# A change to a kernel

A Trainium2 kernel in Tile. Each change is traced through the code before it is run; then its result is given, and at the end why.

## The inputs

From the reference program:

~~~python
D_MODEL = 1024
BATCH = 1
SEQ = 512
DEPTH = 2
GRID_W = 64
CTX_LEN = 256
HEAD_DIM = 64
ROPE_BASE = 10000.0
NEG_INF = -1e30
EPS = 1e-6
POOL_WINDOWS = (2, 4, 8, 16)
POOL_GROUPS = 4
POOL_GROUP_DIM = 64
POOL_W = POOL_GROUPS * POOL_GROUP_DIM
NA_HEADS = 4
NA_ROWS = 8
NA_COLS = 16
NA_W = NA_HEADS * HEAD_DIM
SWA_HEADS = 4
SWA_KV_HEADS = 2
SWA_WINDOW = 128
SWA_BLOCK = 128
MLA_HEADS = 4
MLA_Q_RANK = 256
MLA_KV_RANK = 128
MLA_NOPE = 64
MLA_ROPE = 32
MLA_V = 64
MLA_Q_BLOCK = 128
MLA_SCALE = (MLA_NOPE + MLA_ROPE) ** -0.5
N_BRANCH = 4
BRANCH_W = 256
FFN_HIDDEN = -(-8 * D_MODEL // (3 * 256)) * 256
OFF_NA_K = 0
OFF_NA_V = OFF_NA_K + NA_W
OFF_SWA_K = OFF_NA_V + NA_W
OFF_SWA_V = OFF_SWA_K + SWA_KV_HEADS * HEAD_DIM
OFF_MLA_CKV = OFF_SWA_V + SWA_KV_HEADS * HEAD_DIM
OFF_MLA_KR = OFF_MLA_CKV + MLA_KV_RANK
KV_COLS = OFF_MLA_KR + MLA_ROPE
OFF_NA_Q = KV_COLS
OFF_SWA_Q = OFF_NA_Q + NA_W
OFF_MLA_CQ = OFF_SWA_Q + SWA_HEADS * HEAD_DIM
F32 = jnp.float32
def setup_inputs(seed: int = 0) -> dict:
    key = jax.random.key(seed)
    ks = jax.random.split(key, 24)
    D = D_MODEL
    L = DEPTH
    def nrm(k, shape, s):
        return jax.random.normal(k, shape, F32) * s
    return {
        "x": nrm(ks[0], (BATCH, SEQ, D), 1.0),
        "c": nrm(ks[1], (BATCH, D), 1.0),
        "ctx": nrm(ks[2], (BATCH, CTX_LEN, D), 1.0),
        "c_ctx": nrm(ks[3], (D,), 1.0),
        "ada_w": nrm(ks[4], (L, D, 6 * D), D ** -0.5),
        "ada_b": nrm(ks[5], (L, 6 * D), 0.01),
        "norm1_g": 1.0 + nrm(ks[6], (L, D), 0.1),
        "norm2_g": 1.0 + nrm(ks[7], (L, D), 0.1),
        "w_in": nrm(ks[8], (L, D, IN_COLS), D ** -0.5),
        "pool_w": nrm(ks[9], (L, POOL_GROUPS, POOL_GROUP_DIM, POOL_GROUP_DIM), POOL_GROUP_DIM ** -0.5),
        "pool_scale": 1.0 + nrm(ks[10], (L, POOL_W), 0.1),
        "na_rpb": nrm(ks[11], (L, NA_HEADS, 2 * NA_ROWS - 1, 2 * NA_COLS - 1), 0.1),
        "swa_sink": nrm(ks[12], (L, SWA_HEADS), 0.5),
        "mla_q_norm": 1.0 + nrm(ks[13], (L, MLA_Q_RANK), 0.1),
        "mla_kv_norm": 1.0 + nrm(ks[14], (L, MLA_KV_RANK), 0.1),
        "mla_w_uq": nrm(ks[15], (L, MLA_Q_RANK, MLA_HEADS * (MLA_NOPE + MLA_ROPE)), MLA_Q_RANK ** -0.5),
        "mla_w_uk": nrm(ks[16], (L, MLA_KV_RANK, MLA_HEADS, MLA_NOPE), MLA_KV_RANK ** -0.5),
        "mla_w_uv": nrm(ks[17], (L, MLA_KV_RANK, MLA_HEADS, MLA_V), MLA_KV_RANK ** -0.5),
        "w_branch": nrm(ks[18], (L, N_BRANCH, BRANCH_W, D), BRANCH_W ** -0.5),
        "w_out": nrm(ks[19], (L, D, D), D ** -0.5),
        "ffn_w1": nrm(ks[20], (L, D, FFN_HIDDEN), D ** -0.5),
        "ffn_w3": nrm(ks[21], (L, D, FFN_HIDDEN), D ** -0.5),
        "ffn_w2": nrm(ks[22], (L, FFN_HIDDEN, D), FFN_HIDDEN ** -0.5),
        "final_norm_g": 1.0 + nrm(ks[23], (D,), 0.1),
    }
def setup_inputs(seed=0):
    import zlib
    import numpy as np
    out = dict(_drawn_inputs(seed))
    spreads = {}
    factors = {'ada_b': 2.736, 'na_rpb': 8.0, 'swa_sink': 8.0, 'mla_q_norm': 8.0, 'mla_kv_norm': 3.281}
    for name, (base, spread) in spreads.items():
        noise = np.random.default_rng([zlib.crc32(name.encode()), seed]).standard_normal(out[name].shape)
        drawn = base * np.exp(spread * noise) if base else spread * noise
        out[name] = jnp.asarray(drawn.astype(out[name].dtype))
    for name, factor in factors.items():
        out[name] = (out[name] * factor).astype(out[name].dtype)
    return out
~~~

## The kernel

This version passes the check below. Parts that the changes do not touch are left out, as marked.

~~~python
from collections import deque
from contextlib import ExitStack
import numpy as np
import concourse.bass as bass
import concourse.tile as tile
from concourse import mybir
from concourse.masks import make_identity
from concourse._compat import with_exitstack
F32 = mybir.dt.float32
F32R = mybir.dt.float32r
I32 = mybir.dt.int32
AF = mybir.ActivationFunctionType
# ... lines 13 to 16 left out
D = 1024
NX = 512
NC_ = 256
NT = NX + NC_
KD = D // 128
# ... lines 22 to 24 left out
GRID_W = 64
PADW = 47
MLA_SCALE = 96 ** -0.5
EPS = 1e-6
O_NA_K, O_NA_V, O_SWA_K, O_SWA_V, O_CKV, O_KR = 0, 256, 512, 640, 768, 896
O_NA_Q, O_SWA_Q, O_CQ, O_POOL, O_GATE = 928, 1184, 1440, 1696, 1952
PL = (0, NX)
PC = (NX, NT)
class Stream:
    def __init__(self):
        self.jobs, self.gen, self.job, self.late = deque(), None, None, []
    def add(self, run, load=None):
        job = {"run": run, "load": load, "w": None, "done": False}
        self.jobs.append(job)
        return job
# ... lines 40 to 42 left out
    def defer(self, us, fn, key=None):
        self.late.append([us, fn, key])
    def need(self, *keys):
        while any(e[2] in keys for e in self.late):
            e = next(e for e in self.late if e[2] in keys)
            self.late.remove(e)
            e[1]()
# ... lines 50 to 71 left out
    def until(self, job, late=True):
        while not job["done"]:
            self.step()
        if late:
            self.flush()
# ... lines 77 to 90 left out
def kernel_body(ctx: ExitStack, tc: tile.TileContext, a: dict, out: bass.AP):
    nc = tc.nc
    cp = ctx.enter_context(tc.tile_pool(name="cp", bufs=1))
    hp = ctx.enter_context(tc.tile_pool(name="hp", bufs=1))
    xp = ctx.enter_context(tc.tile_pool(name="xp", bufs=1))
    wp = ctx.enter_context(tc.tile_pool(name="wp", bufs=1))
    rp = ctx.enter_context(tc.tile_pool(name="rp", bufs=1))
    tp = ctx.enter_context(tc.tile_pool(name="tp", bufs=1))
    pp = ctx.enter_context(tc.tile_pool(name="pp", bufs=1, space=PSUM))
    dp = ctx.enter_context(tc.tile_pool(name="dp", bufs=1, space=DRAM))
    ctx.enter_context(tc.manual_schedule(engines={mybir.EngineType.SP}))
    RBUFS = {"q": 4, "k": 4, "v": 4, "y": 8, "c": 7}
    def big(tag, shape, dtype, name):
        return rp.tile(shape, dtype, tag=tag, name=name, bufs=RBUFS[tag])
    def tmp(shape, dtype, name):
        return tp.tile(shape, dtype, tag="t", name=name, bufs=7)
    def psum(tag, name, n=512):
        return pp.tile([128, 512], F32, tag=tag, name=name, bufs={"mm": 3, "sc": 2, "tr": 2, "pv": 1}[tag])[:, :n]
    def act_copy(o, i, scale=1.0):
        nc.scalar.activation(out=o, in_=i, func=AF.Copy, scale=scale)
    def sub_hi(o, i, hi):
        nc.vector.tensor_tensor(out=o, in0=i, in1=hi.bitcast(F32), op=ALU.subtract)
    def mm3(ps, ah, al, bh, bl, start, stop):
        nc.tensor.matmul(ps, ah, bh, start=start, stop=False)
        nc.tensor.matmul(ps, ah, bl, start=False, stop=False)
        nc.tensor.matmul(ps, al, bh, start=False, stop=stop)
    def split_w(raw, shape, name, tiles=None):
        hi, lo = tiles or (wp.tile(shape, F32R, tag="w" + t, name=name + t, bufs=4) for t in ("hi", "lo"))
        act_copy(hi, raw)
        cur["lo"].tensor_tensor(out=lo, in0=raw, in1=hi.bitcast(F32), op=ALU.subtract)
        return hi, lo
    def load_w(src, shape, name, tiles=None):
        raw = wp.tile(shape, F32, tag="wraw", name=name + "r", bufs=3)
        nc.sync.dma_start(raw, src)
        return split_w(raw, shape, name, tiles)
    def slab(w, c0, name, r0=0, kn=KD, keep=None):
        out = []
        for k in range(0, kn, 4):
            n = min(4, kn - k)
            src = w[r0 + 128 * k:r0 + 128 * (k + n), c0:c0 + 128].rearrange("(k p) c -> p k c", p=128)
            tiles = [big(keep, [128, n, 128], F32R, name + t) for t in ("hi", "lo")] if keep else None
# ... lines 132 to 136 left out
    st = Stream()
    cur = {"side": 0, "lo": nc.gpsimd, "wants": (1.0, 1.5, 1.0, 1.0)}
    def mm_piece(ps, w, h, piece):
        kn = w[-1][2] + w[-1][3]
        s0, s1 = piece
        for hi, lo, k0, n in w:
            for j in range(n):
                hh, hl = h[k0 + j]
                mm3(ps, hi[:, j, :], lo[:, j, :], hh[:, s0:s1], hl[:, s0:s1], k0 + j == 0, k0 + j == kn - 1)
            ada_run(cur["side"])
            yield n * 3 * (s1 - s0) / 2400
    def feat_job(w, c0, name, pieces, post):
        def run(ws):
            for p in pieces:
                ps = psum("mm", "ps_" + name, p[1] - p[0])
                yield from mm_piece(ps, ws, cur["h"], p)
                post(ps, p)
        return st.add(run, lambda: slab(w, c0, name))
    ident = cp.tile([128, 128], F32, name="ident")
    make_identity(nc, ident)
# ... lines 157 to 187 stand in the diff
        ps = psum("sc", "ps_c", 16)
# ... lines 189 to 226 stand in the diff
            yield
            if k == KD - 1:
                row = tmp([4, 512], F32, "adar")
                act_copy(row, ps[0:4, :])
                yield
                ps2 = psum("tr", "ps_adat", 16)
                for j in range(4):
# ... lines 234 to 241 stand in the diff
            if next(ada, 0) == 0:
                return
    def newton(src, n, mean):
        v, y, t = (cp.tile([128, 8], F32, tag=f"nw{c}", name=f"nw{c}", bufs=2)[:, :n] for c in "vyt")
        V = nc.vector
        V.tensor_scalar(out=v, in0=src, scalar1=mean, scalar2=EPS, op0=ALU.mult, op1=ALU.add)
        V.tensor_scalar(out=t.bitcast(I32), in0=v.bitcast(I32), scalar1=1, scalar2=None, op0=ALU.logical_shift_right)
        V.tensor_scalar(out=y.bitcast(I32), in0=t.bitcast(I32), scalar1=-1, scalar2=0x5F3759DF, op0=ALU.mult, op1=ALU.add)
        for _ in range(3):
            V.scalar_tensor_tensor(out=t, in0=y, scalar=-0.5, in1=v, op0=ALU.mult, op1=ALU.mult)
            V.tensor_tensor(out=t, in0=t, in1=y, op=ALU.mult)
            V.scalar_tensor_tensor(out=y, in0=t, scalar=1.5, in1=y, op0=ALU.add, op1=ALU.mult)
        return y
    def square_add(acc, src, first):
        if first:
            nc.scalar.activation(out=acc, in_=src, func=AF.Square)
        else:
            sq = tmp([128, src.shape[1]], F32, "nsq")
# ... lines 260 to 263 left out
        ps = psum("tr", "ps_ssq", 2 * nt)
# ... lines 265 to 272 left out
        ps = psum("sc", "ps_rstd", n)
        nc.tensor.matmul(ps, ones, dg, start=True, stop=True)
        return ps
    class Norm:
# ... lines 277 to 287 left out
        def apply(self, piece):
            s0, s1 = piece
            n, cond = s1 - s0, 0 if s0 < NX else 1
            rstd = rstd_rows(self.dg[piece], n)
            for k in range(KD):
                sh, sc = (mods[self.l][:, b + k, cond:cond + 1] for b in self.b)
                t = tmp([128, n], F32, "nh")
                nc.vector.scalar_tensor_tensor(out=t, in0=cur["x"][k][:, s0:s1], scalar=sc, in1=rstd, op0=ALU.mult, op1=ALU.mult)
                hh, hl = (t_[:, s0:s1] for t_ in cur["h"][k])
                nc.scalar.activation(out=hh, in_=t, func=AF.Identity, bias=sh)
                nc.vector.scalar_tensor_tensor(out=hl, in0=t, scalar=sh, in1=hh.bitcast(F32), op0=ALU.add, op1=ALU.subtract)
    def new_h():
        return [(hp.tile([128, NT], F32R, name=f"hh{k}", tag=f"hh{k}"), hp.tile([128, NT], F32R, name=f"hl{k}", tag=f"hl{k}"))
                for k in range(KD)]
    def new_x(name, n):
        return [xp.tile([128, n], F32, name=f"{name}{k}", tag=f"x{k}") for k in range(KD)]
    def x_half(t, j):
        rows = a["x"][0, 128 * t:128 * t + 128] if t < 4 else a["ctx"][0, 128 * (t - 4):128 * (t - 3)]
        return rows[:, 512 * j:512 * j + 512]
    def transposed(tiles, k, piece, name):
        s0, s1 = piece
        ps = psum("mm", name, s1 - s0)
# ... lines 310 to 336 stand in the diff
    for t in range(6):
# ... lines 338 to 367 stand in the diff
        w_in = a["w_in"][l]
        pieces = (PL,) if last else (PL, PC)
        split = ((0, 256), (256, 512)) if last else (PL, PC)
        TQ = NX if last else NT
# ... lines 372 to 378 stand in the diff
        def tm_jobs():
            ps = []
            def load(k):
                raw = wp.tile([128, 416], F32, tag="wraw", name="tmr", bufs=3)
                for o, c0, n in ((0, O_NA_V, 256), (256, O_SWA_V, 128), (384, O_KR, 32)):
                    nc.sync.dma_start(raw[:, o:o + n], w_in[128 * k:128 * k + 128, c0:c0 + n])
# ... lines 385 to 391 stand in the diff
                    mm3(ps[t], hh[:, c], hl[:, c], w[0], w[1], k == 0, k == KD - 1)
                yield 18 * 416 / 2400
                if k == KD - 1:
                    for t in range(6):
                        v = tmp([128, 416], F32, "tmv")
# ... lines 397 to 405 stand in the diff
            def halves():
                for e in range(2):
                    v = big("v", [128, 6, 128], F32R, "v")
                    act_copy(v[:, :, 0:64], raw[:, :, e, :])
                    sub_hi(v[:, :, 64:128], raw[:, :, e, :], v[:, :, 0:64])
                    vs.append(v)
            def load():
                src_fn(raw.rearrange("p t h d -> p t (h d)"))
                st.defer(6.0, halves, key)
            st.defer(wait, load, key)
            return vs
        def na_v(pr, wait):
            def src(flat):
                lat = vst[0:NX, 128 * pr:128 * pr + 128].rearrange("(r c) d -> c r d", c=GRID_W)
                for i in range(3):
                    nc.scalar.dma_start(flat[:, i, :], lat[8 + 16 * i:24 + 16 * i])
                nc.scalar.dma_start(flat[0:64, 3, :], lat[0:8])
                nc.scalar.dma_start(flat[64:128, 3, :], lat[56:64])
                nc.scalar.dma_start(flat[:, 4:6, :], vst[NX:NT, 128 * pr:128 * pr + 128].rearrange("(t p) d -> p t d", p=128))
            return load_v(src, wait, f"nav{pr}")
        def swa_v():
            return load_v(lambda flat: nc.scalar.dma_start(flat, vst[:, 256:384].rearrange("(t p) d -> p t d", p=128)), 0.0, "swv")
        def pool_job(i, ys):
# ... lines 429 to 434 stand in the diff
                        nc.sync.dma_start(wr[64 * g:64 * g + 64, 64 * g:64 * g + 64], a["pool_w"][l, 2 * i + g])
                    w_.extend(cp.tile([128, 128], F32R, tag="pw" + t, name="pw" + t) for t in "hl")
                    act_copy(w_[0], wr)
                    sub_hi(w_[1], wr, w_[0])
                return w_
            def post(ps, piece):
                s0, s1 = piece
                n = s1 - s0
                if s0 == 0:
                    y.extend(pair("y", TQ, "yp"))
                    ys.append(y)
                b0 = big("v", [128, 528], F32, "pb")
                nc.vector.memset(b0[:, 0:8], 0.0)
                nc.vector.memset(b0[:, n + 8:n + 16], 0.0)
                act_copy(b0[:, 8:n + 8], ps)
                prev, lo, hi, both = b0, 1, n + 16, (1, 3)[i]
                for j in range((2, 4)[i]):
                    dst = big("k", [128, 528], F32, "pb")
                    rows = slice(0, 128) if j < both else slice(64, 128)
                    if j == 0:
                        x0, x1 = prev[:, 0:hi - 1], prev[:, 1:hi]
                    else:
                        q = 1 << (j - 1)
                        lo, hi = lo + q, hi - q
                        x0, x1 = prev[rows, lo - q:hi - q], prev[rows, lo + q:hi + q]
                    nc.vector.tensor_tensor(out=dst[rows, lo:hi], in0=x0, in1=x1, op=ALU.add)
                    if j >= both:
                        nc.vector.tensor_copy(dst[0:64, 8:n + 8], prev[0:64, 8:n + 8])
                    prev = dst
                m = big("v", [128, n], F32, "pm")
                u = b0[:, 8:n + 8]
                nc.vector.scalar_tensor_tensor(out=m, in0=prev[:, 8:n + 8], scalar=pedge[:, i, 16:17], in1=u, op0=ALU.mult, op1=ALU.subtract)
                for e, c0 in ((0, 0), (8, n - 8)):
                    c = slice(c0, c0 + 8)
                    nc.vector.tensor_tensor(out=m[:, c], in0=prev[:, c0 + 8:c0 + 16], in1=pedge[:, i, e:e + 8], op=ALU.mult)
                    nc.vector.tensor_tensor(out=m[:, c], in0=m[:, c], in1=u[:, c], op=ALU.subtract)
                mhi, mlo = y[0][:, s0:s1], y[1][:, s0:s1]
                def halves():
# ... lines 473 to 486 stand in the diff
                return (slab(w_in, O_GATE + D * i + 128 * m, "gate"),
# ... lines 488 to 494 stand in the diff
                    merged[m] = xp.tile([128, TQ], F32, tag=f"x{m}", name="mg")
                if i == 3:
                    mh[m] = pair("qkvc"[m // 2], TQ, "mh")
                for s0, s1 in pieces:
                    n = s1 - s0
                    pg = psum("mm", "ps_gate", n)
                    yield from mm_piece(pg, w[0], cur["h"], (s0, s1))
                    py = psum("mm", "ps_y", n)
                    for k in range(2):
                        mm3(py, w[1][0][:, k, :], w[1][1][:, k, :], y[k][0][:, s0:s1], y[k][1][:, s0:s1], k == 0, k == 1)
                    t = tmp([128, n], F32, "gt")
                    nc.scalar.activation(out=t, in_=pg, func=AF.Tanh, scale=0.5)
# ... lines 507 to 517 left out
        def stat(name):
            return cp.tile([128, 1], F32, tag=name, name=name, bufs=4)
        def p_tile():
            return rp.tile([128, NT], F32, tag="p", name="p", bufs=3)
        def neg(mx, scale=-1.0):
# ... lines 523 to 530 left out
        def attend(heads):
            def turn(ps, ch, res):
                jobs, where = [], []
# ... lines 534 to 538 left out
                for g0 in range(0, len(jobs), 4):
                    grp = jobs[g0:g0 + 4]
                    n = 128 * len(grp)
                    tr = psum("tr", "tr", n)
                    for j, (qi, c0) in enumerate(grp):
                        nc.tensor.transpose(tr[:, 128 * j:128 * j + 128], ps[qi][0][:, c0:c0 + 128], ident)
                    ph, pl = (rp.tile([128, 512], F32R, tag=t, name=t, bufs=3)[:, :n] for t in ("ph", "pl"))
# ... lines 546 to 550 left out
            def product(ch, where, probs, out):
                acc = psum("pv", "pv", 256)
                i, nmm = 0, 2 * len(ch)
                for (v, rows, uses), s in zip(ch, where):
                    q0, nq, c = uses[0][0], len(uses), 128 * (s % 4)
# ... lines 556 to 648 left out
        def na_q_job(pr):
            q = []
            def post(ps, piece):
                if not q:
                    q.extend(new_q())
                split_q(ps, piece, q, True)
            return feat_job(w_in, O_NA_Q + 128 * pr, "naq", pieces, post), q
# ... lines 656 to 670 left out
            def add():
                for v, (j0, nj) in enumerate(((8, 24), (0, 32), (0, 24))):
                    nc.vector.tensor_tensor(out=bt[:, v, :nj, :], in0=raw[:, :, j0:j0 + nj].rearrange("p r j -> p j r"),
                                            in1=nam[:, v, :nj, :], op=ALU.add)
# ... lines 675 to 744 left out
        def swa_heads(g, kd, kl, q, v, y):
            def tile_p(e, b):
                sink = sinkb[:, l, 2 * g + e:2 * g + e + 1]
                b0, b1 = max(b - 1, 0), min(b + 1, 3)
# ... lines 749 to 780 left out
        def slab_uq(pr):
            raw = wp.tile([128, 2, 2, 96], F32, tag="wraw", name="uqr", bufs=3)
# ... lines 783 to 790 left out
        def rope_keys():
            krt = tmp([128, 2, 4, 16], F32, "krt")
            nc.sync.dma_start(krt, a["k_kr"])
            t1, t2 = (tmp([128, 4, 16], F32, "krx") for _ in range(2))
            x1, x2 = kr[:, 0:4, 0:16], kr[:, 0:4, 16:32]
            cs, sn = krt[:, 0], krt[:, 1]
            nc.vector.tensor_tensor(out=t1, in0=x1, in1=sn, op=ALU.mult)
            nc.vector.tensor_tensor(out=t2, in0=x2, in1=sn, op=ALU.mult)
            nc.vector.tensor_tensor(out=x1, in0=x1, in1=cs, op=ALU.mult)
            nc.vector.tensor_tensor(out=x1, in0=x1, in1=t2, op=ALU.subtract)
            nc.vector.tensor_tensor(out=x2, in0=x2, in1=cs, op=ALU.mult)
            nc.vector.tensor_tensor(out=x2, in0=x2, in1=t1, op=ALU.add)
        def rope_rows_job(kt):
            def run(_):
                kt.extend([new_k(2), new_k(2)])
                for s0, s1 in (PL, PC):
                    ps = psum("mm", "ps_kr", s1 - s0)
                    for i in range(s0 // 128, s1 // 128):
                        nc.tensor.transpose(ps[0:32, 128 * i - s0:128 * i - s0 + 128], kr[:, i, :], ident)
                    for e in range(2):
                        act_copy(kt[e][0][64:96, s0:s1], ps[0:32])
                    for e in range(2):
# ... lines 813 to 819 stand in the diff
                    box.extend(dst())
                s0, s1 = piece
                n = s1 - s0
                hi, lo = (t[:, s0:s1] for t in box[i])
                act_copy(hi, ps)
                sub_hi(lo, ps, hi)
                if i == 0:
                    acc_[piece] = tmp([128, n], F32, "nacc")
                acc = acc_[piece]
                square_add(acc, ps, i == 0)
                if i < len(box) - 1:
                    return
                def stats():
                    dg = rstd_diag(acc, n, 1.0 / (128 * len(box)))
                    def rest():
                        rstd = rstd_rows(dg, n)
                        for j, b in enumerate(box):
# ... lines 837 to 843 stand in the diff
                st.defer(2.0, stats)
            jobs = [feat_job(w_in, c0 + 128 * i, name, pieces_, lambda ps, p, i=i: keep(i, ps, p)) for i in range((1, 2)[name == "cq"])]
            return jobs[-1], box
        def mla_q_job(pr, tab, cq):
            qs = []
            def run(wq):
                for e in range(2):
                    q = new_q()
                    qs.append(q)
                    for s0, s1 in pieces:
                        n = s1 - s0
                        ps = psum("mm", "ps_uq", n)
                        for k in range(2):
                            mm3(ps, wq[0][:, k, e, :], wq[1][:, k, e, :], cq[k][0][:, s0:s1], cq[k][1][:, s0:s1], k == 0, k == 1)
                        src = ps[0:96]
                        if s0 == 0:
                            f, t = tmp([128, 512], F32, "qf"), tmp([128, 512], F32, "qt")
                            nc.vector.tensor_tensor(out=f[0:96], in0=ps[0:96], in1=tab[0:96], op=ALU.mult)
                            nc.vector.tensor_tensor(out=t[64:96], in0=ps[96:128], in1=tab[96:128], op=ALU.mult)
                            nc.vector.tensor_tensor(out=f[64:96], in0=f[64:96], in1=t[64:96], op=ALU.add)
                            src = f[0:96]
                        act_copy(q[0][0:96, s0:s1], src)
                        sub_hi(q[1][0:96, s0:s1], src, q[0][0:96, s0:s1])
                        yield 6 * n / 2400
            return st.add(run, lambda: slab_uq(pr)), qs
        def mla_k_job(pr, ck, kt):
            def run(wk):
                for s0, s1 in (PL, PC):
                    ps = psum("mm", "ps_uk", s1 - s0)
                    mm3(ps, wk[0], wk[1], ck[0][:, s0:s1], ck[1][:, s0:s1], True, True)
                    for e in range(2):
                        r = slice(64 * e, 64 * e + 64)
                        act_copy(kt[e][0][0:64, s0:s1], ps[r])
                        sub_hi(kt[e][1][0:64, s0:s1], ps[r], kt[e][0][0:64, s0:s1])
                    yield 3 * (s1 - s0) / 2400
            return st.add(run, lambda: load_w(a["mla_w_uk"][l].rearrange("c h d -> c (h d)")[:, 128 * pr:128 * pr + 128], [128, 128], "uk"))
        def mla_v_job(ck, vs):
            def run(wv):
                vs.extend(big("v", [128, 6, 128], F32R, "v") for _ in range(4))
                for t0 in range(0, 6, 2):
                    ps = psum("mm", "ps_uv").rearrange("p (t c) -> p t c", t=2)
                    for t in range(2):
                        c = slice(128 * (t0 + t), 128 * (t0 + t) + 128)
                        mm3(ps[:, t, :], ck[0][:, c], ck[1][:, c], wv[0], wv[1], True, True)
                    for e in range(4):
                        act_copy(vs[e][:, t0:t0 + 2, 0:64], ps[:, :, 64 * e:64 * e + 64])
                    for e in range(4):
                        sub_hi(vs[e][:, t0:t0 + 2, 64:128], ps[:, :, 64 * e:64 * e + 64], vs[e][:, t0:t0 + 2, 0:64])
                    yield 6 * 256 / 2400
            return st.add(run, lambda: load_w(a["mla_w_uv"][l].rearrange("c h d -> c (h d)"), [128, 256], "uv"))
        def mla_heads(qs, kt, v, y):
# ... lines 895 to 897 left out
            def tile_p(e, b):
# ... lines 899 to 909 left out
                nc.scalar.activation(out=p[:, NX:NT], in_=sx, func=AF.Exp, bias=nm, scale=MLA_SCALE, accum_out=s2)
                nc.vector.tensor_tensor(out=s1, in0=s1, in1=s2, op=ALU.add)
                normalise(p, NT, s1)
# ... lines 913 to 916 left out
            heads = []
            for half in range(2):
                heads += two_heads(y, lambda e: of(e, half), nat_view(256 * half))
            if not last:
                heads += two_heads(y, lambda e: ctx_att(lambda ps, i: qk3(ps, e, NX + 128 * i, NX, NC_), v[e], None, MLA_SCALE), nat_view(NX))
            return heads
        def mix():
# ... lines 924 to 946 stand in the diff
            for m in range(4):
                g = gate_job(0, y_pool, m)
            st.need("bias0", "nav0")
            st.drive(attend(na_heads(k0, q0, v0, bias[0:2], y_na[0])))
            jk, k1 = na_k_job(1)
            tab = [big("c", [128, 512 + 128 * i], F32, "tab") for i in range(2)]
            nc.sync.dma_start(tab[0], a["k_rope"][:, 0, :])
            nc.sync.dma_start(tab[1][:, 0:512], a["k_rope"][:, 1, :])
            nc.sync.dma_start(tab[1][:, 512:640], a["k_swap"])
            tab = [tab[0], tab[1][:, 0:512], tab[1][:, 512:640]]
            vs = swa_v()
# ... lines 958 to 964 stand in the diff
            st.drive(attend(na_heads(k1, q1, v1, bias[2:4], y_na[1])))
# ... lines 966 to 972 stand in the diff
                gate_job(1, y_na, m)
            st.need("swv")
            heads = [h for g, q in enumerate((qs0, qs1)) for h in swa_heads(g, ks[g], ks[2 + g], q, vs[g], y_swa[g])]
            st.drive(attend(heads))
            kt, vm = [], []
            rope_rows_job(kt)
            mtab = big("c", [128, 512], F32, "mtab")
            nc.sync.dma_start(mtab, a["k_mrope"])
            mla_v_job(ck[0], vm)
            gate_job(1, y_na, 6)
            mla_k_job(0, ck[0], kt)
            _, qm = mla_q_job(0, mtab, cq)
            st.until(gate_job(1, y_na, 7))
            y_mla = [pair("y", TQ, "ym") for _ in range(2)]
# ... lines 987 to 990 left out
            _, qm = mla_q_job(1, mtab, cq)
# ... lines 992 to 1039 left out
        def project_jobs(w, name, h_, b, new_norm, first, rest, r0=0, kn=KD):
# ... lines 1041 to 1056 left out
            def run(m, w_):
                late = new_norm and rest and m >= 4
                if late:
                    kept[m] = w_
                yield from go(m, w_, (first,) if late else (first, *rest))
# ... lines 1062 to 1075 left out
        _, nm2 = project_jobs(a["w_out"][l], "wo", mh, 16, lambda: Norm(l, 2, TQ), split[0], split[1:])
# ... lines 1077 to 1084 left out
        def first_ffn_job(g):
            def run(w):
                g.append(pair("q", TQ, "g"))
                for i, p in enumerate(split):
                    ps = []
                    for j in range(2):
                        ps.append(psum("mm", "ps_w13", p[1] - p[0]))
                        yield from mm_piece(ps[j], w[j], cur["h"], p)
                        if i == 0:
                            (nm2[0].stats, nm2[0].apply)[j](split[1])
                    swiglu(g[0], *ps, p)
# ... lines 1096 to 1111 left out
        for part in PARTS:
# ... lines 1113 to 1120 left out
            if end:
                make = (lambda: Norm(1, 0, NX)) if last else (lambda: Norm(1, 1, NT))
            j, nm = project_jobs(a["ffn_w2"][l], "w2", g, 40, make, PL, pieces[1:], 128 * hc0, part)
            hc0 += part
        st.until(j)
        norm = nm[0]
        if not last:
            ada_run(1000)
            cur["side"] = 0
# ... lines 1130 to 1145 stand in the diff
            o = tmp([128, 512], F32, "o")
            ps = psum("mm", "ps_o")
            for k in range(4):
                nc.tensor.transpose(ps[:, 128 * k:128 * k + 128], xs[4 * j + k][:, 128 * t:128 * t + 128], ident)
            nc.vector.tensor_copy(o, ps)
            nc.sync.dma_start(out[0, 128 * t:128 * t + 128, 512 * j:512 * j + 512], o)
_INS = ["x", "c", "ctx", "c_ctx", "ada_w", "ada_b", "norm1_g", "norm2_g", "w_in", "pool_w", "pool_scale", "na_rpb", "swa_sink",
        "mla_q_norm", "mla_kv_norm", "mla_w_uq", "mla_w_uk", "mla_w_uv", "w_branch", "w_out", "ffn_w1", "ffn_w3", "ffn_w2",
        "final_norm_g"]
_OUTS = [((1, 512, 1024), "float32")]
def _angles(n, dim):
# ... lines 1157 to 1159 left out
    row, col = (t // GRID_W).astype(np.float32), (t % GRID_W).astype(np.float32)
    ang = np.concatenate([row[:, None] * inv, col[:, None] * inv], axis=-1).astype(np.float64)
    return np.cos(ang).astype(np.float32), np.sin(ang).astype(np.float32)
def _constants():
# ... lines 1164 to 1173 left out
    cr, sr = _angles(NX, 32)
# ... lines 1175 to 1182 left out
    for v, (blk, first, nj) in enumerate(((0, 0, 24), (1, 8, 32), (3, 40, 24))):
        cq = 16 * blk + c16
        lo = np.clip(cq - 8, 0, 48)
# ... lines 1186 to 1189 left out
    q, kk = np.arange(128)[:, None], np.arange(128)[None]
# ... lines 1191 to 1203 left out
def kernel(**inputs):
# ... lines 1205 to 1215 left out
    for i, (shape, dtype) in enumerate(_OUTS):
        outs.append(nc.dram_tensor(f"out_{i}_dram", shape, mybir.dt.from_np(np.dtype(dtype)), kind="ExternalOutput").ap())
# ... lines 1218 to 1221 left out
~~~

## The check

Each version is built for the chip and then run in the instruction-level simulator with its race detector on. The run must end, and the outputs must be finite and agree with the reference within bounds. A version can fail by a data race, a semaphore race, a deadlock, NaN or inf, wrong values, a read of memory that it has not written, or a refusal by the build. The simulator fills memory that was never written with NaN and refuses most reads of bytes that still belong to an earlier tile. Tile gives a tile its slot at its first write; tiles of one tag take their slots in the order in which the code first writes them, while other ready work may be reordered; a deadlock over slots is found when the kernel is built.

## Change 1, to the kernel above

~~~diff
--- before.py
+++ after.py
@@ -157,31 +157,42 @@
     ones = cp.tile([128, 128], F32, name="ones")
     nc.vector.memset(ones, 1.0)
     swm = cp.tile([128, 384], F32, name="swm")
-    nc.sync.dma_start(swm, a["k_swmask"])
     pedge = cp.tile([128, 2, 17], F32, name="pedge")
-    nc.sync.dma_start(pedge, a["k_pool"])
-    cols, mods = [], []
-    for l in range(2):
-        cols.append(cp.tile([128, 72], F32, name=f"cols{l}"))
-        mods.append(cp.tile([128, 48, 2], F32, name=f"mod{l}"))
     sinkb = cp.tile([128, 2, 4], F32, name="sinkb")
-    nc.sync.dma_start(sinkb, a["swa_sink"].rearrange("(o l) h -> o l h", o=1).broadcast_to([128, 2, 4]))
+    cols = cp.tile([128, 128], F32, name="cols")
+    cols2 = cp.tile([128, 18], F32, name="cols2")
+    mods = [cp.tile([128, 48, 2], F32, name=f"mod{l}") for l in range(2)]
     csp = cp.tile([128, KD, 4], F32R, name="csp")
-    cs32 = cp.tile([128, KD, 2], F32, name="cs32")
-    C_AB, C_N1, C_N2, C_PS, C_QN, C_KV = 0, 48, 56, 64, 66, 68
-    def load_cols(l):
-        rows = tmp([72, 128], F32, "rows")
-        for src, o, n in (("ada_b", C_AB, 48), ("norm1_g", C_N1, 8), ("norm2_g", C_N2, 8), ("pool_scale", C_PS, 2),
-                          ("mla_q_norm", C_QN, 2), ("mla_kv_norm", C_KV, 1)):
-            nc.scalar.dma_start(rows[o:o + n, :], a[src][l].rearrange("(r c) -> r c", c=128))
-        ps = psum("sc", "ps_rows", 69)
-        nc.tensor.transpose(ps, rows[:69, :], ident[:69, :69])
-        nc.vector.tensor_copy(cols[l][:, :69], ps)
-    def silu_c():
+    def c_ada(l, b):
+        return cols[:, 48 * l + b:48 * l + b + 4]
+    def c_norm(which, l, m):
+        c0 = 96 + 16 * which + 8 * l + m
+        return cols[:, c0:c0 + 4]
+    def c_pool(l, i):
+        return cols2[:, 2 * l + i:2 * l + i + 1]
+    def c_rms(l, n, i):
+        c0 = 4 + 2 * l + i if n == 2 else 8 + l
+        return cols2[:, c0:c0 + 1]
+    def rows_of(src):
+        return src.rearrange("l (r c) -> (l r) c", c=128)
+    def load_c():
         cr = tmp([8, 2, 128], F32, "cr")
-        ct = tmp([8, 2, 128], F32, "ct")
         nc.sync.dma_start(cr[:, 0, :], a["c"].rearrange("o (r c) -> (o r) c", c=128))
         nc.sync.dma_start(cr[:, 1, :], a["c_ctx"].rearrange("(r c) -> r c", c=128))
+        return cr
+    def load_rows(parts):
+        rows = tmp([128, 128], F32, "rows")
+        n = 0
+        for src in parts:
+            nc.sync.dma_start(rows[n:n + src.shape[0], :], src)
+            n += src.shape[0]
+        return rows, n
+    def turn_rows(rows, n, dst):
+        ps = psum("sc", "ps_rows", n)
+        nc.tensor.transpose(ps, rows[:n, :], ident[:n, :n])
+        nc.vector.tensor_copy(dst, ps)
+    def silu_c(cr):
+        ct = tmp([8, 2, 128], F32, "ct")
         nc.scalar.activation(out=ct, in_=cr, func=AF.Tanh, scale=0.5)
         nc.vector.scalar_tensor_tensor(out=ct, in0=ct, scalar=1.0, in1=cr, op0=ALU.add, op1=ALU.mult)
         nc.vector.tensor_scalar(out=ct, in0=ct, scalar1=0.5, scalar2=None, op0=ALU.mult)
@@ -189,38 +200,45 @@
         for j in range(2):
             nc.tensor.transpose(ps[:, 8 * j:8 * j + 8], ct[:, j, :], ident[:8, :8])
         src = ps.rearrange("p (j k) -> p k j", j=2)
-        nc.vector.tensor_copy(cs32, src)
         act_copy(csp[:, :, 0:2], src)
         sub_hi(csp[:, :, 2:4], src, csp[:, :, 0:2])
-    def ada_cols(l, b, src):
-        v = mods[l][:, b, :]
-        nc.vector.tensor_scalar(out=v, in0=src, scalar1=cols[l][:, C_AB + b:C_AB + b + 1], scalar2=None, op0=ALU.add)
-        kind, m = divmod(b, KD)
+    def ada_cols(l, b0, src):
+        def wide(v):
+            return v.rearrange("p (b o) -> p b o", o=1).broadcast_to([128, 4, 2])
+        v = mods[l][:, b0:b0 + 4, :]
+        nc.vector.tensor_tensor(out=v, in0=src, in1=wide(c_ada(l, b0)), op=ALU.add)
+        kind, m = divmod(b0, KD)
         if kind in (1, 4):
-            c0 = (C_N1 if kind == 1 else C_N2) + m
-            nc.vector.tensor_scalar(out=v, in0=v, scalar1=1.0, scalar2=cols[l][:, c0:c0 + 1], op0=ALU.add, op1=ALU.mult)
+            nc.vector.scalar_tensor_tensor(out=v, in0=v, scalar=1.0, in1=wide(c_norm(kind // 4, l, m)), op0=ALU.add, op1=ALU.mult)
         elif kind in (2, 5):
             nc.vector.tensor_scalar(out=v, in0=v, scalar1=0.5, scalar2=None, op0=ALU.mult)
+    ada0 = []
+    def ada_w(l, b0, k):
+        return a["ada_w"][l][128 * k:128 * k + 128, 128 * b0:128 * b0 + 512]
     def ada_all():
-        groups = [(0, b) for b in range(16, 48, 4)] + [(1, b) for b in range(0, 48, 4)]
+        groups = [(0, b) for b in (0, 8, 4, 12, *range(16, 48, 4))] + [(1, b) for b in range(0, 48, 4)]
         steps = [(l, b0, k) for l, b0 in groups for k in range(KD)]
         w = {}
         def prepare(i):
             if i >= len(steps):
                 return
             l, b0, k = steps[i]
-            raw = rp.tile([128, 512], F32, tag="p", name="adaraw", bufs=3)
-            nc.sync.dma_start(raw, a["ada_w"][l][128 * k:128 * k + 128, 128 * b0:128 * b0 + 512])
+            if i < len(ada0):
+                raw = ada0[i]
+            else:
+                raw = rp.tile([128, 512], F32, tag="p", name="adaraw", bufs=3)
+                nc.sync.dma_start(raw, ada_w(l, b0, k))
             w[i] = [rp.tile([128, 512], F32R, tag=t, name="ada" + t, bufs=3) for t in ("ph", "pl")]
             act_copy(w[i][0], raw)
-            sub_hi(w[i][1], raw, w[i][0])
+            eng = nc.gpsimd if i < len(ada0) and i % 3 == 1 else nc.vector
+            eng.tensor_tensor(out=w[i][1], in0=raw, in1=w[i][0].bitcast(F32), op=ALU.subtract)
         prepare(0)
         prepare(1)
         yield
         for i, (l, b0, k) in enumerate(steps):
             prepare(i + 2)
             if k == 0:
-                ps = psum("pv", "ps_ada")
+                ps = psum("tr" if i < len(ada0) else "pv", "ps_ada")
             wh, wl = w.pop(i)
             nc.tensor.matmul(ps[0:4, :], csp[:, k, :], wh, start=(k == 0), stop=False)
             nc.tensor.matmul(ps[0:4, :], csp[:, k, :], wl, start=False, stop=(k == KD - 1))
@@ -234,8 +252,8 @@
                     nc.tensor.transpose(ps2[:, 4 * j:4 * j + 4], row[:, 128 * j:128 * j + 128], ident[:4, :4])
                 red = cp.tile([128, 4, 2], F32, tag="adared", name="adared", bufs=1)
                 nc.vector.tensor_reduce(out=red, in_=ps2.rearrange("p (j s c) -> p j c s", s=2, c=2), axis=AX.X, op=ALU.add)
-                for j in range(4):
-                    ada_cols(l, b0 + j, red[:, j, :])
+                ada_cols(l, b0, red)
+                yield
     ada = ada_all()
     def ada_run(n):
         for _ in range(n):
@@ -310,27 +328,35 @@
         for t in range(s0 // 128, s1 // 128):
             nc.tensor.transpose(ps[:, 128 * t - s0:128 * t - s0 + 128], tiles[t][:, 128 * k:128 * k + 128], ident)
         return ps
-    h = cur["h"] = new_h()
-    silu_c()
+    cur["h"] = new_h()
+    cr = load_c()
+    rows = load_rows([rows_of(a[n]) for n in ("ada_b", "norm1_g", "norm2_g")])
     xt = []
     for t in range(6):
         xt.append([big("y" if t < 4 else "c", [128, 512], F32, "xt") for _ in range(2)])
         for j in range(2):
             nc.sync.dma_start(xt[t][j], x_half(t, j))
-    ada0 = []
     for g in range(2):
         for j in range(2):
-            for kk in range(KD):
-                raw = big(("q", "k", "v")[kk % 3], [128, 512], F32, "ada0")
-                nc.sync.dma_start(raw, a["ada_w"][0][128 * kk:128 * kk + 128, 1024 * j + 512 * g:1024 * j + 512 * g + 512])
+            for k in range(KD):
+                raw = big("qkv"[k % 3], [128, 512], F32, "ada0")
+                nc.sync.dma_start(raw, ada_w(0, 8 * j + 4 * g, k))
                 ada0.append(raw)
-    for l in range(2):
-        load_cols(l)
+    nc.sync.dma_start(swm, a["k_swmask"])
+    nc.sync.dma_start(pedge, a["k_pool"])
+    nc.sync.dma_start(sinkb, a["swa_sink"].rearrange("(o l) h -> o l h", o=1).broadcast_to([128, 2, 4]))
+    silu_c(cr)
+    turn_rows(*rows, cols)
     ssq = cp.tile([128, 12], F32, tag="ssq", name="ssq")
     for t in range(6):
         for j in range(2):
             sq = tmp([128, 512], F32, "sq")
-            nc.scalar.activation(out=sq, in_=xt[t][j], func=AF.Square, accum_out=ssq[:, 2 * t + j:2 * t + j + 1])
+            col = ssq[:, 2 * t + j:2 * t + j + 1]
+            if j == 0:
+                nc.scalar.activation(out=sq, in_=xt[t][j], func=AF.Square, accum_out=col)
+            else:
+                nc.vector.tensor_tensor_reduce(out=sq, in0=xt[t][j], in1=xt[t][j], scale=1.0, scalar=0.0, op0=ALU.mult,
+                                               op1=ALU.add, accum_out=col)
     ssum = cp.tile([128, 6], F32, tag="ssum", name="ssum")
     nc.vector.tensor_reduce(out=ssum, in_=ssq.rearrange("p (t j) -> p t j", j=2), axis=AX.X, op=ALU.add)
     r = newton(ssum, 6, 1.0 / D)
@@ -338,30 +364,28 @@
         for j in range(2):
             nc.vector.tensor_scalar(out=xt[t][j], in0=xt[t][j], scalar1=r[:, t:t + 1], scalar2=None, op0=ALU.mult)
     xn = new_x("xn", NT)
-    for k in range(KD):
+    def turn_xn(k):
         tiles = [t[k // 4] for t in xt]
         act_copy(xn[k][:, 0:NX], transposed(tiles, k % 4, PL, "ps_xt"))
         nc.vector.tensor_copy(xn[k][:, NX:NT], transposed(tiles, k % 4, PC, "ps_xt"))
-    for g in range(2):
-        ps2 = psum("tr", "ps_ada0t", 16)
-        for j in range(2):
-            ps = psum("sc", "ps_ada0")
-            for kk in range(KD):
-                nc.tensor.matmul(ps[0:2, :], cs32[:, kk, :], ada0[16 * g + 8 * j + kk], start=(kk == 0), stop=(kk == KD - 1))
-            row = tmp([2, 512], F32, "ada0r")
-            act_copy(row, ps[0:2, :])
-            for b in range(4):
-                nc.tensor.transpose(ps2[:, 8 * j + 2 * b:8 * j + 2 * b + 2], row[:, 128 * b:128 * b + 128], ident[:2, :2])
-        for b in range(4):
-            for j in range(2):
-                ada_cols(0, 8 * j + 4 * g + b, ps2[:, 8 * j + 2 * b:8 * j + 2 * b + 2])
-            k = 4 * g + b
-            for c, (s0, s1) in enumerate((PL, PC)):
-                t = tmp([128, s1 - s0], F32, "nh")
-                nc.vector.tensor_scalar(out=t, in0=xn[k][:, s0:s1], scalar1=mods[0][:, 8 + k, c:c + 1],
-                                        scalar2=mods[0][:, k, c:c + 1], op0=ALU.mult, op1=ALU.add)
-                act_copy(h[k][0][:, s0:s1], t)
-                sub_hi(h[k][1][:, s0:s1], t, h[k][0][:, s0:s1])
+    def start_h(k):
+        for c, (s0, s1) in enumerate((PL, PC)):
+            t = tmp([128, s1 - s0], F32, "nh")
+            nc.vector.tensor_scalar(out=t, in0=xn[k][:, s0:s1], scalar1=mods[0][:, 8 + k, c:c + 1],
+                                    scalar2=mods[0][:, k, c:c + 1], op0=ALU.mult, op1=ALU.add)
+            hi, lo = (t_[:, s0:s1] for t_ in cur["h"][k])
+            act_copy(hi, t)
+            sub_hi(lo, t, hi)
+    ada_run(11)
+    for k in range(KD):
+        turn_xn(k)
+        ada_run(1)
+    ada_run(2)
+    for k in range(4):
+        start_h(k)
+    rows2 = load_rows([rows_of(a[n]) for n in ("pool_scale", "mla_q_norm", "mla_kv_norm")]
+                      + [a["final_norm_g"].rearrange("(r c) -> r c", c=128)])
+    turn_rows(*rows2, cols2)
     norm = None
     for l in range(2):
         last = l == 1
@@ -372,7 +396,6 @@
         vst = dp.tile([NT, 384], F32, name=f"vst{l}")
         merged = [None] * KD
         mh = [None] * KD
-        col = cols[l]
         def pair(tag, n, name):
             return [big(tag, [128, n], F32R, name + t) for t in "hl"]
         kr = cp.tile([128, 6, 32], F32, name="kr", tag="kr")
@@ -385,7 +408,7 @@
                 return split_w(raw, [128, 416], "tm")
             def run(k, w):
                 if k == 0:
-                    ps.extend(psum(("mm", "mm", "mm", "sc", "sc", "tr")[t], "ps_tm", 416) for t in range(6))
+                    ps.extend(psum(("mm", "mm", "mm", "sc", "sc", "tr" if last else "pv")[t], "ps_tm", 416) for t in range(6))
                 hh, hl = cur["h"][k]
                 for t in range(6):
                     c = slice(128 * t, 128 * t + 128)
@@ -397,9 +420,7 @@
                         act_copy(v, ps[t])
                         nc.vector.tensor_copy(kr[:, t, :], v[:, 384:416])
                         nc.scalar.dma_start(vst[128 * t:128 * t + 128, :], v[:, 0:384])
-            for k in range(KD):
-                j = st.add(lambda w, k=k: run(k, w), lambda k=k: load(k))
-            return j
+            return [st.add(lambda w, k=k: run(k, w), lambda k=k: load(k)) for k in range(KD)]
         def load_v(src_fn, wait, key):
             raw = big("c", [128, 6, 2, 64], F32, "vraw")
             vs = []
@@ -429,6 +450,8 @@
             y, w_ = [], []
             def weights():
                 if not w_:
+                    if i == 1:
+                        st.need("pool0")
                     wr = tmp([128, 128], F32, "pwr")
                     nc.vector.memset(wr, 0.0)
                     for g in range(2):
@@ -473,14 +496,14 @@
                     w = weights()
                     act_copy(mhi, m)
                     sub_hi(mlo, m, mhi)
-                    st.defer(5.0, lambda: project_(w), "pool")
+                    st.defer(5.0, lambda: project_(w), f"pool{i}")
                 def project_(w):
                     ps2 = psum("pv", "ps_pw", n)
                     mm3(ps2, w[0], w[1], mhi, mlo, True, True)
-                    sc = col[:, C_PS + i:C_PS + i + 1]
+                    sc = c_pool(l, i)
                     nc.scalar.activation(out=mhi, in_=ps2, func=AF.Copy, scale=sc)
                     nc.vector.scalar_tensor_tensor(out=mlo, in0=ps2, scalar=sc, in1=mhi.bitcast(F32), op0=ALU.mult, op1=ALU.subtract)
-                st.defer(10.0, halves, "pool")
+                st.defer(10.0, halves, f"pool{i}")
             return feat_job(w_in, O_POOL + 128 * i, "pool", pieces, post)
         def gate_job(i, y, m, before=None):
             def load():
@@ -488,7 +511,7 @@
                         block(a["w_branch"][l, i][:, 128 * m:128 * m + 128].rearrange("(k p) c -> p k c", p=128), [128, 2, 128], "wb"))
             def run(w):
                 if i == 0 and m == 0:
-                    st.need("pool")
+                    st.need("pool0", "pool1")
                 if before:
                     before(m)
                 if i == 0:
@@ -813,7 +836,7 @@
                         sub_hi(kt[e][1][64:96, s0:s1], ps[0:32], kt[e][0][64:96, s0:s1])
                     yield (s1 - s0) / 1200
             return st.add(run)
-        def rms_jobs(c0, g0, dst, pieces_, name):
+        def rms_jobs(c0, dst, pieces_, name):
             box, acc_ = [], {}
             def keep(i, ps, piece):
                 if not box:
@@ -837,7 +860,7 @@
                             hi, lo = (t[:, s0:s1] for t in b)
                             f = tmp([128, n], F32, "cf")
                             nc.vector.tensor_tensor(out=f, in0=hi.bitcast(F32), in1=lo.bitcast(F32), op=ALU.add)
-                            nc.vector.scalar_tensor_tensor(out=f, in0=f, scalar=col[:, g0 + j:g0 + j + 1], in1=rstd, op0=ALU.mult, op1=ALU.mult)
+                            nc.vector.scalar_tensor_tensor(out=f, in0=f, scalar=c_rms(l, len(box), j), in1=rstd, op0=ALU.mult, op1=ALU.mult)
                             act_copy(hi, f)
                             sub_hi(lo, f, hi)
                     st.defer(2.5, rest)
@@ -924,23 +947,38 @@
             nam = big("c", [128, 3, 32, 8], F32, "nam")
             nc.sync.dma_start(nam, a["k_namask"])
             y_pool = []
-            pool = [pool_job(i, y_pool) for i in range(2)]
-            jq0, q0 = na_q_job(0)
-            st.until(pool[0], False)
-            if norm:
+            bias, v = [], []
+            def after_tm():
+                v.extend((na_v(0, 0.0), na_v(1, 20.0)))
+                rope_keys()
+                cur["lo"] = nc.gpsimd
+            cur["lo"] = nc.vector
+            if not last:
+                tm = tm_jobs()
+                for k in range(4):
+                    st.until(tm[k], False)
+                    ada_run(5)
+                for k in range(4, KD):
+                    start_h(k)
+                jobs = [pool_job(i, y_pool) for i in range(2)]
+                jq0, q0 = na_q_job(0)
+                st.until(tm[-1], False)
+                after_tm()
+                st.until(jobs[1], False)
+            else:
+                jobs = [pool_job(i, y_pool) for i in range(2)]
+                jq0, q0 = na_q_job(0)
+                st.until(jobs[0], False)
                 norm.stats(PC)
-            st.until(pool[1], False)
-            if norm:
+                st.until(jobs[1], False)
                 norm.apply(PC)
-            cur["lo"] = nc.vector
-            tm = tm_jobs()
+                tm = tm_jobs()
+                st.until(tm[-1], False)
+                after_tm()
             jk, k0 = na_k_job(0)
             bias = [na_bias(e, nam) for e in range(2)]
-            st.until(tm, False)
-            cur["lo"] = nc.gpsimd
-            v0, v1 = na_v(0, 0.0), na_v(1, 20.0)
-            rope_keys()
             st.until(jk, False)
+            v0, v1 = v
             bias += [na_bias(2 + e, nam) for e in range(2)]
             jq1, q1 = na_q_job(1)
             y_na = [pair("y", TQ, "yn") for _ in range(2)]
@@ -958,7 +996,7 @@
             g = gate_job(0, y_pool, 4)
             st.until(g)
             _, qs0 = swa_q_job(0, tab)
-            jc, ck = rms_jobs(O_CKV, C_KV, lambda: [pair("c", NT, "ck")], (PL, PC), "ckv")
+            jc, ck = rms_jobs(O_CKV, lambda: [pair("c", NT, "ck")], (PL, PC), "ckv")
             for m in range(5, KD):
                 g = gate_job(0, y_pool, m)
             st.need("bias1", "nav1")
@@ -966,7 +1004,7 @@
             st.until(g)
             jk, ks = swa_k_job(tab)
             jq, qs1 = swa_q_job(1, tab)
-            jc, cq = rms_jobs(O_CQ, C_QN, lambda: [pair("c", TQ, "cq") for _ in range(2)], pieces, "cq")
+            jc, cq = rms_jobs(O_CQ, lambda: [pair("c", TQ, "cq") for _ in range(2)], pieces, "cq")
             st.until(jq)
             y_swa = [pair("y", TQ, "ys") for _ in range(2)]
             for m in range(6):
@@ -1130,16 +1168,10 @@
             xst = dp.tile([KD, 128, NX], F32, name="xst")
             for k in range(KD):
                 nc.scalar.dma_start(xst[k], cur["x"][k][:, 0:NX])
-    fr = tmp([8, 128], F32, "fr")
-    nc.sync.dma_start(fr, a["final_norm_g"].rearrange("(r c) -> r c", c=128))
-    ps = psum("mm", "ps_f", 8)
-    nc.tensor.transpose(ps, fr, ident[:8, :8])
-    fng = cp.tile([128, KD], F32, name="fng")
-    nc.vector.tensor_copy(fng, ps)
     xs = cur["x"]
     rstd = rstd_rows(rstd_diag(norm.acc, NX, 1.0 / D), NX)
     for k in range(KD):
-        nc.vector.scalar_tensor_tensor(out=xs[k][:, 0:NX], in0=xs[k][:, 0:NX], scalar=fng[:, k:k + 1], in1=rstd,
+        nc.vector.scalar_tensor_tensor(out=xs[k][:, 0:NX], in0=xs[k][:, 0:NX], scalar=cols2[:, 10 + k:11 + k], in1=rstd,
                                        op0=ALU.mult, op1=ALU.mult)
     for t in range(4):
         for j in range(2):
~~~

### Trace

1. Hunks in order.
 - Setup: `swm`, `pedge` and `sinkb` loads move later. `cols` becomes [128,128] and `cols2` [128,18]. `load_c`, `load_rows`, `turn_rows` (PSUM "sc") and the accessors are new; `cs32` goes.
 - `ada_cols` takes four blocks at once. `ada_all` gains groups 0, 8, 4, 12 from `ada0` (tags q/k/v), uses "tr" for them, and yields once more per group.
 - Prologue: `cr` and rows load first on SP; half the squares go to VectorE; `turn_xn`, `start_h` and `ada_run` calls interleave; the old fp32 ada block goes.
 - `tm_jobs` returns a list; its sixth bank is "pv" in layer 0. Pool keys split into `pool0`/`pool1`.
 - `rms_jobs` loses `g0`; `mix` reorders tm before pool in layer 0; the tail uses `cols2`.

2. Column indices. `cols` rows: ada_b 2*48 = 96, norm1 16, norm2 16, total 128, the tile exactly. `c_norm` is `96 + 16 * which + 8 * l + m`; `kind // 4` gives 0 for kind 1 and 1 for kind 4; the last start is 96+16+8+4 = 124, ending at 128. `cols2`: pool 4, q norm 4, kv norm 2, final 8, total 18. `c_pool` reaches 3, `c_rms` 4..7 or 8..9, and the tail 10..17. `len(box)` is 2 for cq and 1 for ckv, so `n == 2` picks rightly.

3. `turn_rows`: `rows[:n, :]` is [n,128], `ident[:n, :n]` matches, and the output is [128,n] fp32 in one bank. All n rows are loaded before the transpose. Legal and fully written.

4. `ada_cols` arithmetic. `red` is [128,4,2]; `wide` gives [128,4,2] with a zero step on the last dimension. The result is bias add, then `(v+1)*norm` for kinds 1 and 4, or 0.5 scaling for 2 and 5. This equals the old per-block form. All operands are SBUF on VectorE.

5. Does `ada0[i]` match step i? The list is filled for (g,j) = (0,0),(0,1),(1,0),(1,1), b0 = 8j+4g = 0, 8, 4, 12. The groups are `(0, 8, 4, 12, ...)`, with eight k each. They match. `len(ada0)` is read when the generator runs, after filling to 32.

6. Count generator calls. Call 1 is the initial yield. Each group uses 8 step yields, one after `act_copy(row, ...)`, and one after `ada_cols`: 10. `ada_run(11)` finishes b0=0. Eight `ada_run(1)` calls do the matmuls of b0=8, and `ada_run(2)` reaches its `ada_cols`. So mods 0..3 and 8..11 exist before `start_h(0..3)`. Four `ada_run(5)` calls make 20, finishing b0=4 and b0=12, so `start_h(4..7)` reads written mods. Exactly complete, neither short by one.

7. Can tm read h[4] early? `st.until(tm[3], False)` returns when `job["done"]`; tm[4] reads `cur["h"][4]` only in its run. Whether `step` enters the next run in the same call lies in the omitted lines 50 to 71. The printed loop tests `done` after each step, and nothing printed shows a read too early. The loads touch weights alone.

8. SP order: is there a cycle? SP is manual, so tm weights queue behind all 32 `ada0` loads, whose tags have 4 slots. Per group q takes k=0,3,6, the k tag 1,4,7, v takes 2,5. The last q load (12th) needs the 8th released: step 19. The last k-tag load needs step 20 split. `prepare(20)` runs in step 18, which in code follows tm[0]. Its ph slot needs the matmuls of step 17. Those matmuls need `csp` and `ada0` data, and a "tr" bank; none needs tm weights. `silu_c` uses `cr`, which is loaded before everything. So the waits go one way: step 17, split 20, `ada0` loads, tm[0]. Only SP is fixed in order; the PE work of steps 16 and 17 is ready and may go ahead. Tag "t" holds nothing between that an early step needs. No cycle.

9. PSUM in tm, layer 0. `ps_tm` holds mm x3, sc x2, pv x1. The ada group accumulator and `ps_adat` take the two "tr" banks. `start_h` needs none, and pool jobs come after. In layer 1 `ada_run(1000)` has finished, so "tr" is free. Eight banks, no overlap. The accumulation groups are in separate tiles, so no `first_mm` clears another group's bits, which the PSUM page of the Trainium skill says would corrupt sums silently.

10. Leftover prepares. Step 30 calls `prepare(32)` and step 31 `prepare(33)`. Their ph and pl tiles keep two of three slots until ada resumes, which may be after the attention; where `side` rises is left out. Does attention then lock? `turn` takes one ph/pl pair per four jobs and may take several groups. `product` goes over `zip(ch, where)`, reading `s` with `128 * (s % 4)`, and both halves belong to the same chunk. If `where` rises with `ch`, the products of group 0 need only group 0, so they can run before group 1 is written and release the slot. That serialises without a cycle, given that PE work may be reordered. Lines 534 to 538, which build `where`, are omitted; the printed lines show no cycle, but this stays the main risk.

11. Pool keys. `pwh`/`pwl` have one buffer in `cp`. For i=1 `weights` first does `st.need("pool0")`, so every deferred `project_` of pool0, the last reader of its weights, is written before the next pair is first written. `need` loops until no entry with that key remains, including those `halves` adds. Without that, pool1's weights could precede pool0's reader in code. It closes the case.

12. Tag "v" with the earlier `na_v`. nav0 may take two of four slots among the pool tiles, leaving two for `b0` and `m`. A later `m` may wait for an earlier `m`, whose reader is `halves`; that needs y and no v slot. Pool1's matmuls have three mm banks to land in meanwhile, so the slab loads ahead of the weight load still drain. The second `na_v` waits 20 µs. Slower at worst; no cycle is visible.

13. Engines and numerics. The GpSimd subtraction reads `raw` and `w` in SBUF only, legal since GpSimd may not touch PSUM. `tensor_tensor_reduce` takes both inputs from one SBUF tile, so the quadrants agree, and its `accum_out` column differs from ScalarE's, with the reduce after both. The ada split gives (chi+clo)(whi+wlo), close to the former fp32 product.

14. Moved loads. `swm`, `pedge` and `sinkb` are loaded before layer 0 uses them; `rows2` is transposed before the pool and rms jobs. `kr` is written by tm before `rope_keys`. `v0, v1 = v` follows `after_tm` on both branches.

15. Weighing. No fault is certain. The riskiest new access is the mods read in `start_h(4..7)`, closed by the exact call count of step 6. Possible but unproved is a slot lock over ph/pl or "v" (steps 10 and 12). The forecast is a pass, with deadlock as the chief alternative.

Verdict before the run: it passes the check (chance of passing: 66 in 100).

### Result

The version passed the check.

## Why change 1 passed

A near version deadlocked:

~~~text
DeadlockException: Deadlock detected!
Tile pwh_1282 (needed by I-1284, InstActivation from kernel.py::110) is waiting for a slot of tag 'pwh' (without tag= or offset=, a tile's tag is its name) of pool 'cp' (bufs=1); all of that tag's slots are held by pwh_1153.
Tile ps_pw_1229 (needed by I-1230, InstMatmult from kernel.py::114) is waiting for a slot of tag 'pv' of pool 'pp' (bufs=1); all of that tag's slots are held by ps_ada_781.
Tile gatehi_1825 (needed by I-1827, InstActivation from kernel.py::110) is waiting for a slot of tag 'whi' of pool 'wp' (bufs=4); all of that tag's slots are held by gatehi_1422, gatehi_1428, gatehi_1601, gatehi_1607.
[cut]
~~~

From that version to this one:

~~~diff
--- before.py
+++ after.py
@@ -254,4 +254,5 @@
                 nc.vector.tensor_reduce(out=red, in_=ps2.rearrange("p (j s c) -> p j c s", s=2, c=2), axis=AX.X, op=ALU.add)
                 ada_cols(l, b0, red)
+                yield
     ada = ada_all()
     def ada_run(n):
@@ -376,9 +377,9 @@
             act_copy(hi, t)
             sub_hi(lo, t, hi)
-    ada_run(10)
+    ada_run(11)
     for k in range(KD):
         turn_xn(k)
         ada_run(1)
-    ada_run(1)
+    ada_run(2)
     for k in range(4):
         start_h(k)
@@ -957,6 +958,5 @@
                 for k in range(4):
                     st.until(tm[k], False)
-                    ada_run(5 if k < 2 else 4)
-                ada_run(1)
+                    ada_run(5)
                 for k in range(4, KD):
                     start_h(k)
~~~

The tight place is the point where the modulation generator stops before the pool jobs. From step 32 on, `psum("tr" if i < len(ada0) else "pv", "ps_ada")` takes "pv", which has one buffer.

In this version the first call ends at the bare `yield`, and each group then takes ten: eight steps, one after `act_copy(row, ps[0:4, :])`, one after `ada_cols`. The calls are 11 + 8 + 2 + 20 = 41 = 1 + 4*10, so the generator halts after the fourth `ada_cols`, before step 32.

The near version lacked the last `yield`, so each group took nine, and `ada_cols` ran in the same call as the next group's first step. Its 10 + 8 + 1 + 19 = 38 calls wrote the fourth `ada_cols` only by also starting step 32. That opened a "pv" accumulator needing steps 33 to 39. The message shows it: `ps_pw_1229` waits for 'pv', held by `ps_ada_781`. The blocked projection likely keeps `pwh_1153` held, and `pwh_1282` waits. Gate weights wait as well; the gates' `mm_piece` is where later `ada_run` calls stand. The report is cut and the line raising `side` is left out, so closing the cycle through the gates is likely. The rule, one slot for "pv", is in the code and in the message.

On a chip. No chip run of this version is shown, and a pass in the simulator leaves that open.

The trace in hindsight. The forecast was right. Step 6 decided it with the exact count of 41 calls, but used it only to show that `mods` is written before `start_h`; that the same count keeps step 32 out of "pv" was missed. Step 9 listed the banks during tm and did not ask who holds "pv" at `project_`. Steps 7 and 10 rested on left-out lines; the result settles both doubts, and step 12's "v" doubt, for this build. The count matters there too: 10 + 8 + 1 = 19 calls in the near version wrote `start_h(0..3)` before `ada_cols` for b0=8, which came in call 20. That read is not run; the passing version has 21 calls there and is free of it.

To carry over. When a generator's work is interleaved by counted calls, count to the exact `yield` and check both that the needed write is done and that the same call has not opened the next group's tile in a one-buffer PSUM tag needed by other work first.
